# A change to a kernel

A Trainium2 kernel in Tile for eight cores. Each change is traced through the code before it is run; then its result is given, and at the end why.

## The inputs

From the reference program:

~~~python
D_MODEL = 1024
BATCH = 1
SEQ = 256
DEPTH = 2
N_HYB = (DEPTH + 1) // 2
N_REC = DEPTH // 2
NORM_EPS = 1e-6
CONV_K = 4
D_FF = 2816
D_SSM = D_MODEL
SSM_HEAD_DIM = 64
SSM_HEADS = D_SSM // SSM_HEAD_DIM
SSM_GROUPS = 2
SSM_STATE = 128
SSM_CONV_DIM = D_SSM + 2 * SSM_GROUPS * SSM_STATE
SSD_CHUNK = 128
FOX_HEAD_DIM = 128
FOX_HEADS = 8
D_FOX = FOX_HEADS * FOX_HEAD_DIM
Q_BLOCK = 128
HYB_IN = D_SSM + SSM_CONV_DIM + SSM_HEADS + 3 * D_FOX + FOX_HEADS
D_RNN = D_MODEL
RNN_BLOCKS = 8
RNN_BLOCK = D_RNN // RNN_BLOCKS
RG_LRU_C = 8.0
kernel_name = "hybrid_ssd_fox_rglru_macaron_sandwich"
~~~

The reference program's inputs, by name, type and shape, before any split over the cores:

~~~text
x: bfloat16 [1, 256, 1024]
norm_g: bfloat16 [2, 6, 1024]
ffn_w_in: bfloat16 [2, 2, 1024, 5632]
ffn_w_out: bfloat16 [2, 2, 2816, 1024]
hyb_w_in: bfloat16 [1, 1024, 5656]
ssm_conv_w: bfloat16 [1, 4, 1536]
ssm_conv_b: bfloat16 [1, 1536]
ssm_dt_bias: bfloat16 [1, 16]
ssm_a_log: bfloat16 [1, 16]
ssm_d: bfloat16 [1, 16]
ssm_norm_g: bfloat16 [1, 1024]
fox_b_f: bfloat16 [1, 8]
hyb_w_out: bfloat16 [1, 2048, 1024]
rec_w_in: bfloat16 [1, 1024, 2048]
rec_conv_w: bfloat16 [1, 4, 1024]
rec_conv_b: bfloat16 [1, 1024]
rec_w_a: bfloat16 [1, 8, 128, 128]
rec_b_a: bfloat16 [1, 1024]
rec_w_x: bfloat16 [1, 8, 128, 128]
rec_b_x: bfloat16 [1, 1024]
rec_lambda: bfloat16 [1, 1024]
rec_w_out: bfloat16 [1, 1024, 1024]
~~~

## The kernel

This version passes the check below. Parts that the changes do not touch are left out, as marked.

~~~python
import contextlib
import numpy as np
import concourse.bass as bass
from concourse import mybir
BF = mybir.dt.bfloat16
F32 = mybir.dt.float32
ALU = mybir.AluOpType
ACT = mybir.ActivationFunctionType
AX = mybir.AxisListType
ALL = ("core_a", "core_b", "hbm")
P = 128
NC = 8
NT = 128
TS = NT // NC
D = 1024
DC = 8
# ... lines 17 to 20 left out
def input_shard_spec():
    return {
# ... lines 23 to 32 left out
        "ssm_dt_bias": (None, ALL),
        "ssm_a_log": (None, ALL),
        "ssm_d": (None, ALL),
        "fox_b_f": (None, ALL),
    }
def kernel(tc, ins, outs):
    nc = tc.nc
# ... lines 40 to 60 stand in the diff
        tc.sbuf_pool(name="wk", bufs=2) as K,
        tc.psum_pool(name="ps", bufs=1) as PS,
# ... lines 63 to 77 stand in the diff
        nc.scalar.dma_start(out=cbt[:], in_=cb_d[:, :])
        nc.scalar.dma_start(out=xtok[1][:], in_=ins["x"][0, P:2 * P, :])
        nc.scalar.preload_act_table_set("natural_log_exp_and_others")
        pid_s = nc.sync.partition_id()
        nc.sync.dma_start(out=gst[:], in_=ins["norm_g"].rearrange("l j (c d) -> (l j c) d", d=P))
        ident = cbt[:, 0:128]
        ones = cbt[:, 128:256]
        maskU = cbt[:, 256:384]
        sel = cbt[:, 384:400]
# ... lines 87 to 89 left out
        def queue_load(dst, src, first):
            todo.append((dst, src, first))
        def load_now(n):
            for _ in range(n):
                dst, src, _f = todo.pop(0)()
                nc.sync.dma_start(out=dst, in_=src)
        def load_after(gate, n):
            for _ in range(n):
                dst, src, first = todo.pop(0)()
                nc.gpsimd.tensor_copy(out=first, in_=gate)
                nc.sync.dma_start(out=dst, in_=src)
        def queue_ffn(i):
# ... lines 102 to 104 left out
            def lin(g):
                if g == 0:
                    t = W.tile([P, DC, 2, FP], BF, name=f"win{i}", tag="win", bufs=2)
# ... lines 108 to 110 left out
                return t[:, :, g, 0:FF], src[:, :, bass.ds(pid_s * FF + g * 2816, FF)], t[0:1, 0, g, 0:1]
            def lout(k):
                if k == 0:
                    o = W.tile([P, 3, D], BF, name=f"wout{i}", tag="wout", bufs=2)
# ... lines 115 to 123 left out
        for h in range(2):
            nc.sync.dma_start(out=xown[h * TS:(h + 1) * TS, :], in_=ins["x"][0, bass.ds(pid_s * TS + h * P, TS), :])
        pid_g = nc.gpsimd.partition_id()
        grp = pid_s // 4
        grg = pid_g // 4
        pst = st([16, P], BF, "pst")
# ... lines 130 to 139 stand in the diff
            nc.gpsimd.dma_start(out=pst[12 + j:13 + j, :], in_=cbias[:, bass.ds(offs[j], P)])
        nc.gpsimd.dma_start(out=pst[15:16, :], in_=ins["ssm_norm_g"][:, :])
        nc.sync.dma_start(out=pstr[0:4, :], in_=ins["rec_conv_w"][0])
        for j, n in enumerate(("rec_conv_b", "rec_b_a", "rec_b_x", "rec_lambda")):
            nc.sync.dma_start(out=pstr[4 + j:5 + j, :], in_=ins[n][:, :])
# ... lines 145 to 156 stand in the diff
        nc.sync.dma_start(out=hwin[:, :, 1, :], in_=hw[:, :, bass.ds(grp * P + 2048, P)])
        nc.sync.dma_start(out=hwin[:, :, 2, :], in_=hw[:, :, bass.ds(grp * P + 2304, P)])
        wdf = W.tile([P, DC, 3], BF, name="wdf")
        nc.sync.dma_start(out=wdf[:, :, 0:2], in_=hw[:, :, bass.ds(pid_s * 2 + 2560, 2)])
        nc.sync.dma_start(out=wdf[:, :, 2:3], in_=hw[:, :, bass.ds(pid_s + 5648, 1)])
        hwout = W.tile([P, 2, D], BF, name="hwout")
        def simple(dst, src, first):
            todo.append(lambda: (dst, src, first))
        simple(hwin[:, :, 3, :], hw[:, :, bass.ds(pid_s * P, P)], hwin[0:1, 0, 3, 0:1])
        for j in range(3):
            simple(hwin[:, :, 4 + j, :], hw[:, :, bass.ds(pid_s * P + 2576 + 1024 * j, P)], hwin[0:1, 0, 4 + j, 0:1])
        for j in range(2):
            simple(hwout[:, j, :], ins["hyb_w_out"][0, bass.ds(pid_s * P + 1024 * j, P), :], hwout[0:1, j, 0:1])
        queue_ffn(1)
        queue_ffn(2)
        rwin = W.tile([P, DC, 2, P], BF, name="rwin")
        rsrc = ins["rec_w_in"][0].rearrange("(c p) f -> p c f", p=P)
        for j in range(2):
            simple(rwin[:, :, j, :], rsrc[:, :, bass.ds(pid_s * P + 1024 * j, P)], rwin[0:1, 0, j, 0:1])
        rwa = W.tile([P, 2, P], BF, name="rwa")
        simple(rwa[:, 0, :], ins["rec_w_a"][0, 0], rwa[0:1, 0, 0:1])
        simple(rwa[:, 1, :], ins["rec_w_x"][0, 0], rwa[0:1, 1, 0:1])
        rwout = W.tile([P, D], BF, name="rwout")
        simple(rwout[:], ins["rec_w_out"][0], rwout[0:1, 0:1])
        queue_ffn(3)
        release = {
            (0, "a", 0): 2, (0, "a", 1): 2, (0, "g", 0): 2,
            (1, "x", 0): 2, (1, "x", 1): 2,
            (1, "a", 0): 1, (1, "a", 1): 1, (1, "g", 0): 2, (1, "g", 1): 1,
            (2, "a", 0): 1, (2, "a", 1): 3,
# ... lines 187 to 198 stand in the diff
                s = cc.sems[sem_i[0]]
                sem_i[0] += 1
                inc = cc.remote_dma_broadcast_einops(dst, src, remote_sem=s, **pat)
                cc.wait_inc(s, inc, acquire=[dst])
            epsc = st([P, 1], F32, "epsc")
            nc.vector.memset(epsc[:], EPS)
            coef = [st([P, 3, TS], F32, f"coef{h}") for h in range(2)]
            for h in range(2):
                nc.vector.memset(coef[h][:, 0, :], 1.0)
            def sigmoid_neg_ln(dst, src, gc):
                nc.vector.tensor_scalar(out=gc, in0=src, scalar1=-43.0, scalar2=None, op0=ALU.max)
                nc.scalar.activation(out=dst, in_=gc, func=ACT.Exp, scale=-1.0)
                nc.scalar.activation(out=dst, in_=dst, func=ACT.Ln, bias=1.0)
                nc.scalar.activation(out=dst, in_=dst, func=ACT.Exp, scale=-1.0)
            def warm(gate, n):
                t = mm_t(tag="y", bufs=2)
                for _ in range(n):
                    nc.tensor.matmul(t[:], ones, gate, start=True, stop=True)
            gps = PS.tile([P, 96], BF, name="gps", tag="ss", bufs=1)
            nc.tensor.transpose(gps[:], gst[:], ident[0:96, 0:96])
            gT = st([P, 12, DC], F32, "gT")
            nc.vector.tensor_copy(out=gT[:], in_=gps[:].rearrange("p (n c) -> p n c", c=DC))
            for l in range(2):
                for j in (1, 5):
                    n = l * 6 + j
                    nc.vector.tensor_scalar(out=gT[:, n, :], in0=gT[:, n, :], scalar1=0.5, scalar2=None, op0=ALU.mult)
            def gb(l, j, n):
                return gT[:, l * 6 + j, :].unsqueeze(2).to_broadcast([P, DC, n])
# ... lines 227 to 233 stand in the diff
                else:
                    nc.vector.scalar_tensor_tensor(out=junk[:], in0=xtok[h][:], scalar=1.0, in1=xtok[h][:], op0=ALU.mult, op1=ALU.mult, accum_out=ssum[:])
                r = kt([P, 1], F32, "r0")
                nc.scalar.activation(out=r[:], in_=ssum[:], func=ACT.Ln, scale=1.0 / D, bias=epsc[:])
                nc.scalar.activation(out=r[:], in_=r[:], func=ACT.Exp, scale=-0.5)
                dr = kt([P, P], BF, "dr")
                nc.vector.tensor_scalar(out=dr[:], in0=ident, scalar1=r[:], scalar2=None, op0=ALU.mult)
                xt = st([P, DC, P], BF, f"xn0_{h}")
                xps = [mm_t() for _ in range(2)]
                for c in range(DC):
                    nc.tensor.matmul(xps[c // 4][:, (c % 4) * P:(c % 4 + 1) * P], xtok[h][:, c * P:(c + 1) * P], dr[:], start=True, stop=True)
                nc.vector.tensor_tensor(out=xt[:, 0:4, :], in0=xps[0][:].rearrange("p (c t) -> p c t", c=4),
                                        in1=gT[:, 0, 0:4].unsqueeze(2).to_broadcast([P, 4, P]), op=ALU.mult)
                for c in range(4, 8):
                    nc.scalar.activation(out=xt[:, c, :], in_=xps[1][:, (c - 4) * P:(c - 3) * P], func=ACT.Copy, scale=gT[:, 0, c:c + 1])
                xn0.append(xt)
# ... lines 250 to 252 left out
            def carry(h, x, gnext):
                xres[h] = x
                g1 = kt([P, DC, TS], F32, f"xg1_{h}")
                nc.gpsimd.tensor_tensor(out=g1[:], in0=x[:], in1=gb(*gnext, TS), op=ALU.mult)
                xg1[h] = g1
                k = kt([P, DC, 3, TS], BF, f"stk{h}")
                nc.gpsimd.tensor_tensor(out=k[:, :, 0, :], in0=x[:], in1=x[:], op=ALU.mult)
                stk[h] = k
            def own_setup():
                xop = PS.tile([P, DC, 2 * TS], BF, name="xop", tag="ss", bufs=1)
                for c in range(DC):
                    nc.tensor.transpose(xop[:, c, :], xown[:, c * P:(c + 1) * P], ident[0:2 * TS, 0:2 * TS])
                for h in range(2):
                    t = kt([P, DC, TS], F32, f"xres{h}", bufs=2)
                    nc.vector.tensor_copy(out=t[:], in_=xop[:, :, h * TS:(h + 1) * TS])
                    carry(h, t, (0, 2))
            def act_in(s, h):
                if s == 0:
                    return lambda c: xn0[h][:, c, :]
                t = agr[s - 1][h]
                return lambda c: t[:, :, c * TS:(c + 1) * TS]
            last_mm = [None]
            pin = []
            def send(s, h, ys):
                o = snd[s % 2][h]
# ... lines 278 to 284 stand in the diff
                w, wo = win[i], wout[i]
                hT = kt([P, 3, P], BF, "hT")
                pss, gss = [], []
                for m in range(3):
                    ps = mm_t()
                    pss.append(ps)
                    for c in range(DC):
                        nc.tensor.matmul(ps[:, 0:P], w[:, c, 0, m * P:(m + 1) * P], xin(c), start=(c == 0), stop=(c == DC - 1))
                    gc = kt([P, P], F32, "tm", bufs=3)
                    sg = kt([P, P], F32, "th", bufs=3)
                    sigmoid_neg_ln(sg[:], ps[:, 0:P], gc[:])
                    gs = kt([P, P], F32, "h1", bufs=3)
                    nc.gpsimd.tensor_tensor(out=gs[:], in0=gc[:], in1=sg[:], op=ALU.mult)
                    gss.append(gs)
                for m in range(3):
                    for c in range(DC):
                        nc.tensor.matmul(pss[m][:, P:2 * P], w[:, c, 1, m * P:(m + 1) * P], xin(c), start=(c == 0), stop=(c == DC - 1))
                    nc.vector.tensor_tensor(out=hT[:, m, :], in0=gss[m][:], in1=pss[m][:, P:2 * P], op=ALU.mult)
                ys = [mm_t(tag="y", bufs=2) for _ in range(2)]
                for m, n in ((0, 0), (1, 0), (0, 1), (1, 1), (2, 0), (2, 1)):
                    last_mm[0] = nc.tensor.matmul(ys[n][:], hT[:, m, :], wo[:, m, n * 512:(n + 1) * 512], start=(m == 0), stop=(m == 2))
                send(s, h, ys)
            last_act = [None]
            xbs = [None, None]
# ... lines 309 to 316 stand in the diff
                nc.vector.tensor_tensor(out=yg[:], in0=yr[:], in1=gb(*gpost, TS), op=ALU.mult)
                s1 = PS.tile([P, TS], F32, name="s1", tag="ss", bufs=1)
                for c in range(DC):
                    nc.tensor.matmul(s1[:], ones, sq[:, c, :], start=(c == 0), stop=(c == DC - 1))
                last = gnext is None
                x = xres[h]
                cf_ = coef[h]
                ln1 = kt([P, TS], F32, "ln1")
                nc.scalar.activation(out=ln1[:], in_=s1[:], func=ACT.Ln, scale=1.0 / D, bias=epsc[:])
                nc.scalar.activation(out=cf_[:, 1, :], in_=ln1[:], func=ACT.Exp, scale=-0.5)
                r1 = cf_[:, 1, :].unsqueeze(1).to_broadcast([P, DC, TS])
                if last:
                    t = kt([P, DC, TS], F32, "t1")
                    nc.vector.tensor_tensor(out=t[:], in0=yg[:], in1=r1, op=ALU.mult)
                    xn = kt([P, DC, TS], BF, "xfin")
                    nc.vector.tensor_tensor(out=xn[:], in0=t[:], in1=x[:], op=ALU.add)
# ... lines 333 to 339 stand in the diff
                    nc.sync.dma_start(out=out[0, h * P:(h + 1) * P, :], in_=fin[h][:])
                    return
                k = stk[h]
                nc.scalar.activation(out=cf_[:, 2, :], in_=ln1[:], func=ACT.Exp, scale=-1.0)
                nc.vector.scalar_tensor_tensor(out=k[:, :, 1, :], in0=yg[:], scalar=2.0, in1=x[:], op0=ALU.mult, op1=ALU.mult)
                nc.scalar.activation(out=k[:, :, 2, :], in_=yg[:], func=ACT.Square)
                y1 = kt([P, DC, TS], F32, "yy1")
                nc.vector.tensor_tensor(out=y1[:], in0=yg[:], in1=gb(*gnext, TS), op=ALU.mult)
                s2 = PS.tile([P, 3, TS], F32, name="s2", tag="ss2", bufs=1)
                for c in range(DC):
                    nc.tensor.matmul(s2[:].rearrange("p k t -> p (k t)"), ones, k[:, c, :, :].rearrange("p k t -> p (k t)"), start=(c == 0), stop=(c == DC - 1))
                q = kt([P, 3, TS], F32, "q")
                nc.vector.tensor_tensor(out=q[:], in0=s2[:], in1=cf_[:], op=ALU.mult)
                v2 = kt([P, TS], F32, "v2")
                nc.vector.tensor_reduce(out=v2[:], in_=q[:].rearrange("p k t -> p t k"), axis=AX.X, op=ALU.add)
                t1 = kt([P, DC, TS], F32, "t1")
                nc.vector.tensor_tensor(out=t1[:], in0=y1[:], in1=r1, op=ALU.mult)
                nc.vector.tensor_tensor(out=t1[:], in0=t1[:], in1=xg1[h][:], op=ALU.add)
                r2 = kt([P, TS], F32, "r2")
                nc.scalar.activation(out=r2[:], in_=v2[:], func=ACT.Ln, scale=1.0 / D, bias=epsc[:])
                last_act[0] = nc.scalar.activation(out=r2[:], in_=r2[:], func=ACT.Exp, scale=-0.5)
                xb = kt([P, DC, TS], BF, "xb")
                nc.vector.tensor_tensor(out=xb[:], in0=t1[:], in1=r2[:].unsqueeze(1).to_broadcast([P, DC, TS]), op=ALU.mult)
                exch(agr[s][h][:], xb[:].rearrange("p c t -> p (c t)"), repeat="R p f -> S p R f")
                load_after(xb[0:1, 0, 0:1], release.get((s, "g", h), 0))
                xbs[h] = xb
                t = kt([P, DC, TS], F32, "t2")
                nc.gpsimd.tensor_tensor(out=t[:], in0=yg[:], in1=r1, op=ALU.mult)
                xn = kt([P, DC, TS], F32, f"xres{h}", bufs=2)
                nc.gpsimd.tensor_tensor(out=xn[:], in0=t[:], in1=x[:], op=ALU.add)
                if gnn is not None:
                    carry(h, xn, gnn)
                else:
                    xres[h] = xn
            for h in range(2):
                ffn_pre(0, 0, h)
            with contextlib.ExitStack() as stack:
# ... lines 377 to 385 stand in the diff
                pT = st([P, 24], F32, "pT")
# ... lines 387 to 399 stand in the diff
                dgs = st([P, 15, P], BF, "dgs")
                for j in range(15):
                    nc.vector.tensor_scalar(out=dgs[:, j, :], in0=ident, scalar1=pT[:, j:j + 1], scalar2=None, op0=ALU.mult)
# ... lines 403 to 410 stand in the diff
                nc.vector.memset(rbuf[:, 0:3], 0.0)
# ... lines 412 to 511 stand in the diff
                    for j in range(2):
                        nc.tensor.matmul(py[:], Xp[b][:, j, :], m[:, j, :], start=(n == 0), stop=(n == 2 * len(Ms) - 1))
                        n += 1
                y1 = kt([P, P], F32, "y1")
# ... lines 516 to 538 stand in the diff
                nc.vector.tensor_reduce(out=mx[:], in_=lg[:, 0:nk], axis=AX.X, op=ALU.max, negate=True)
                pe = kt([P, 2 * P], F32, "pe")
                rs = kt([P, 1], F32, "rs")
                nc.scalar.activation(out=pe[:, 0:nk], in_=lg[:, 0:nk], func=ACT.Exp, bias=mx[:], accum_out=rs[:])
                ri = kt([P, 1], F32, "ri")
                nc.vector.reciprocal(out=ri[:], in_=rs[:])
                pn = kt([P, 2 * P], BF, "pn")
                nc.vector.tensor_scalar(out=pn[:, 0:nk], in0=pe[:, 0:nk], scalar1=ri[:], scalar2=None, op0=ALU.mult)
                pt = PS.tile([P, 2 * P], BF, name="pt", tag="y", bufs=2)
                for b in range(h + 1):
                    nc.tensor.transpose(pt[:, b * P:(b + 1) * P], pn[:, b * P:(b + 1) * P], ident)
                pts = kt([P, 2 * P], BF, "pts")
                nc.vector.tensor_copy(out=pts[:, 0:nk], in_=pt[:, 0:nk])
                po = PS.tile([P, P], F32, name="po", tag="y", bufs=2)
                for b in range(h + 1):
# ... lines 554 to 570 stand in the diff
            wT = st([P, 2, P], F32, "wT")
            def rec_pre1(s, h):
                xin = act_in(s, h)
                ps = mm_t()
                for j in (1, 0):
                    for c in range(DC):
                        nc.tensor.matmul(ps[:, j * P:(j + 1) * P], rwin[:, c, j, :], xin(c), start=(c == 0), stop=(c == DC - 1))
                t0 = h * P
                nc.vector.tensor_copy(out=rbuf[:, 3 + t0:3 + t0 + P], in_=ps[:, P:2 * P])
                pc = mm_t()
                for k in range(4):
                    nc.tensor.matmul(pc[:, 0:P], dgr[:, k, :], rbuf[:, t0 + k:t0 + k + P], start=(k == 0), stop=False)
                nc.tensor.matmul(pc[:, 0:P], dgr[:, 4, :], ones, start=False, stop=True)
                xc = kt([P, P], BF, "xc")
                nc.vector.tensor_copy(out=xc[:], in_=pc[:, 0:P])
                pg = mm_t()
                for j in range(2):
                    nc.tensor.matmul(pg[:, j * P:(j + 1) * P], rwa[:, j, :], xc[:], start=True, stop=True)
                th = kt([P, 2, P], F32, "thr")
                for j in range(2):
                    set0.append(nc.scalar.activation(out=th[:, j, :], in_=pg[:, j * P:(j + 1) * P], func=ACT.Tanh, scale=0.5, bias=ph[:, 21 + j:22 + j]))
                tt = kt([P, P], F32, "tta")
                set0.append(nc.scalar.activation(out=tt[:], in_=th[:, 0, :], func=ACT.Tanh, scale=cl5[:, 1:2], bias=cl5[:, 1:2]))
                a = kt([P, P], F32, "aa")
                set0.append(nc.scalar.activation(out=a[:], in_=th[:, 0, :], func=ACT.Exp, scale=cl5[:, 0:1], bias=cl5[:, 0:1]))
                d1 = kt([P, P], F32, "d1")
# ... lines 597 to 600 left out
                ix = kt([P, P], F32, "ix")
                nc.vector.scalar_tensor_tensor(out=ix[:], in0=th[:, 1, :], scalar=1.0, in1=pc[:, 0:P], op0=ALU.add, op1=ALU.mult)
                x2 = kt([P, P], F32, "x2")
                nc.scalar.activation(out=x2[:], in_=ps[:, 0:P], func=ACT.Square)
                nc.vector.tensor_scalar(out=x2[:], in0=x2[:], scalar1=0.044715, scalar2=1.0, op0=ALU.mult, op1=ALU.add)
                x3 = kt([P, P], F32, "x3")
                nc.vector.tensor_tensor(out=x3[:], in0=x2[:], in1=ps[:, 0:P], op=ALU.mult)
                tg = kt([P, P], F32, "tg")
                set0.append(nc.scalar.activation(out=tg[:], in_=x3[:], func=ACT.Tanh, scale=float(np.sqrt(2.0 / np.pi))))
                g2 = kt([P, P], F32, "g2")
                nc.vector.scalar_tensor_tensor(out=g2[:], in0=tg[:], scalar=1.0, in1=ps[:, 0:P], op0=ALU.add, op1=ALU.mult)
                recs[h] = (a, ix, g2)
            def rec_root():
                sw = kt([P, 2, P], F32, "sw")
# ... lines 615 to 617 left out
            def rec_pre2(s, h):
                a, ix, g2 = recs[h]
                uu = kt([P, P], F32, "uu")
                nc.vector.tensor_tensor(out=uu[:], in0=ix[:], in1=recs["sw"][:, h, :], op=ALU.mult)
                nc.vector.tensor_tensor_scan(out=hsc[h][:], data0=a[:], data1=uu[:], initial=(0.0 if h == 0 else hsc[0][:, P - 1:P]), op0=ALU.mult, op1=ALU.add)
                hr = kt([P, P], BF, "hr")
                nc.vector.scalar_tensor_tensor(out=hr[:], in0=hsc[h][:], scalar=0.5, in1=g2[:], op0=ALU.mult, op1=ALU.mult)
                ys = [mm_t(tag="y", bufs=2) for _ in range(2)]
# ... lines 626 to 662 left out
~~~

## The check

Each version is built for the chip and then run in the instruction-level simulator with its race detector on. The run must end, and the outputs must be finite and agree with the reference within bounds. A version can fail by a data race, a semaphore race, a deadlock, NaN or inf, wrong values, a read of memory that it has not written, or a refusal by the build. The simulator fills memory that was never written with NaN and refuses most reads of bytes that still belong to an earlier tile. Tile gives a tile its slot at its first write; tiles of one tag take their slots in the order in which the code first writes them, while other ready work may be reordered; a deadlock over slots is found when the kernel is built.

## Change 1, to the kernel above

~~~diff
--- before.py
+++ after.py
@@ -40,21 +40,24 @@
     out = outs[0]
     import ml_dtypes
     idx = np.arange(P)
-    cb = np.zeros((P, 128 + 128 + 128 + TS), np.float32)
+    cb = np.zeros((P, 128 + 128 + 128 + TS + 128), np.float32)
     cb[:, 0:128] = np.eye(P)
     cb[:, 128:256] = 1.0
     cb[:, 256:384] = (idx[None, :] >= idx[:, None])
     cb[:, 384:400] = (idx[:, None] % TS == np.arange(TS)[None, :])
-    cf = np.zeros((P, 128 + 384), np.float32)
+    cf = np.zeros((P, 128 + 128 + 3), np.float32)
     cf[:, 0:128] = np.where(idx[None, :] <= idx[:, None], 0.0, NEG)
-    cf[:, 128:512] = 1.0
-    cf[:, 128] = cf[:, 256] = cf[:, 384] = 0.0
-    gmn = np.zeros((2, NC, 128), np.float32)
-    gmn[0, 0:4] = 1.0
-    gmn[1, 4:8] = 1.0
+    cb[:, 400:528] = (idx[None, :] % TS == idx[:, None] % TS) & (idx[None, :] // 64 == idx[:, None] // 64)
+    cf[:, 256:259] = (1.0, 1.0, -1.0)
+    c3 = np.zeros((3, 516), np.float32)
+    for j in range(3):
+        c3[j, j * P:(j + 1) * P] = 1.0
+    c3[:, 384:387] = np.eye(3)
+    c3[:, 387] = (1.0, 1.0, -1.0)
+    c3[:, 388:516] = 1.0
     cb_d = nc.inline_tensor(cb.astype(ml_dtypes.bfloat16), name="const_bf")
     cf_d = nc.inline_tensor(cf, name="const_f32")
-    gm_d = nc.inline_tensor(gmn, name="const_gm")
+    c3_d = nc.inline_tensor(c3, name="const_3")
     with (
         tc.sbuf_pool(name="wts", bufs=1) as W,
         tc.sbuf_pool(name="per", bufs=1) as S,
@@ -63,15 +66,15 @@
     ):
         def st(shape, dt, name):
             return S.tile(shape, dt, name=name)
-        one_buf = {"junk", "u", "au", "dtb", "thc", "sgc", "L1", "M1", "seg", "kb", "bc", "jk", "vt"}
-        shared_tag = {"aa": "thz", "tta": "zz", "d1": "gmk", "ix": "rg", "uu": "y2", "thr": "L",
-                      "tg": "y1", "g2": "jk2", "hr": "ysm", "xc": "sqy", "sw": "lg", "tm": "tm", "dr": "sqy"}
+        one_buf = {"junk", "L1", "M1", "seg", "bc", "vt"}
+        shared_tag = {"aa": "zc", "tta": "zz", "d1": "gmk", "ix": "gcx", "uu": "y2", "thr": "L", "x2": "sgx", "x3": "y1",
+                      "hr": "ysm", "xc": "sqy", "sw": "lg", "dr": "sqy"}
         def kt(shape, dt, name, bufs=None):
             return K.tile(shape, dt, name=name, tag=shared_tag.get(name, name), bufs=1 if name in one_buf and name not in shared_tag else bufs)
         def mm_t(dt=F32, n=512, tag="mm", bufs=3):
             return PS.tile([P, n], dt, name=tag, tag=tag, bufs=bufs)
         xtok = [st([P, D], BF, f"xtok{h}") for h in range(2)]
-        cbt = st([P, 400], BF, "cbt")
+        cbt = st([P, 528], BF, "cbt")
         gst = st([96, P], BF, "gst")
         xown = st([2 * TS, D], BF, "xown")
         nc.sync.dma_start(out=xtok[0][:], in_=ins["x"][0, 0:P, :])
@@ -130,10 +133,11 @@
         pstr = st([8, P], BF, "pstr")
         cw, cbias = ins["ssm_conv_w"], ins["ssm_conv_b"]
         offs = [pid_g * P, grg * P + 1024, grg * P + 1280]
-        hs = st([P, 5], BF, "hs")
-        nc.gpsimd.dma_start(out=hs[:, 0:2], in_=ins["ssm_dt_bias"][0].partition_broadcast(P))
-        nc.gpsimd.dma_start(out=hs[:, 2:3], in_=ins["fox_b_f"][0].partition_broadcast(P))
-        nc.gpsimd.dma_start(out=hs[:, 3:5], in_=ins["ssm_a_log"][0].partition_broadcast(P))
+        hs = st([P, 2], BF, "hs")
+        nc.gpsimd.dma_start(out=hs[:], in_=ins["ssm_a_log"][0].partition_broadcast(P))
+        bst = st([3, 1], BF, "bst")
+        nc.gpsimd.dma_start(out=bst[0:2, :], in_=ins["ssm_dt_bias"][0].rearrange("(a b) -> a b", b=1))
+        nc.gpsimd.dma_start(out=bst[2:3, :], in_=ins["fox_b_f"][0].rearrange("(a b) -> a b", b=1))
         for j in range(3):
             nc.gpsimd.dma_start(out=pst[4 * j:4 * j + 4, :], in_=cw[0, :, bass.ds(offs[j], P)])
         for j in range(3):
@@ -145,12 +149,12 @@
         dsk = st([P, 1], BF, "dsk")
         for j in range(2):
             nc.gpsimd.dma_start(out=dsk[64 * j:64 * j + 64, :], in_=ins["ssm_d"][0, j:j + 1].partition_broadcast(64))
-        cft = st([P, 512], F32, "cft")
+        cft = st([P, 259], F32, "cft")
         nc.sync.dma_start(out=cft[:], in_=cf_d[:, :])
         negm = cft[:, 0:128]
-        rmask = cft[:, 128:512]
-        gm = st([NC, P], F32, "gm")
-        nc.sync.dma_start(out=gm[:], in_=gm_d[bass.ds(grp, 1)].rearrange("g r p -> (g r) p"))
+        gmask = cbt[:, 400:528]
+        c3t = st([3, 516], F32, "c3t")
+        nc.sync.dma_start(out=c3t[:], in_=c3_d[:, :])
         hw = ins["hyb_w_in"][0].rearrange("(c p) f -> p c f", p=P)
         hwin = W.tile([P, DC, 7, P], BF, name="hwin")
         nc.sync.dma_start(out=hwin[:, :, 0, :], in_=hw[:, :, bass.ds(pid_s * P + 1024, P)])
@@ -187,12 +191,12 @@
             (3, "a", 0): 1, (3, "a", 1): 1, (3, "g", 0): 2,
         }
         NS = 6
-        snd = [[st([P, D], BF, f"snd{s}_{h}") for h in range(2)] for s in range(2)]
-        rcv = [[st([P, D], BF, f"rcv{s}_{h}") for h in range(2)] for s in range(NS)]
+        snd = [[st([P, D + 2 * s], BF, f"snd{s}_{h}") for h in range(2)] for s in range(2)]
+        rcv = [[st([P, D + 2 if s == 1 else D], BF, f"rcv{s}_{h}") for h in range(2)] for s in range(NS)]
+        rcvF = [st([P, D], BF, f"rcvF{h}") for h in range(2)]
         agr = [[st([P, NC, P], BF, f"agr{s}_{h}") for h in range(2)] for s in range(NS - 1)]
         fin = [st([P, D], BF, f"fin{h}") for h in range(2)]
-        sqr = [st([NC, P], F32, f"sqr{h}") for h in range(2)]
-        shared = [t[:] for r in rcv for t in r] + [t[:] for r in agr for t in r] + [t[:] for t in fin] + [t[:] for t in sqr]
+        shared = [t[:] for r in rcv for t in r] + [t[:] for r in agr for t in r] + [t[:] for t in fin] + [t[:] for t in rcvF]
         with tc.collective(replica_groups=[list(range(8))], shared_outs=shared, sems=4 * NS + 2) as cc:
             sem_i = [0]
             def exch(dst, src, **pat):
@@ -227,7 +231,7 @@
             xn0 = []
             warm(cbt[:, 0:128].unsqueeze(1).to_broadcast([P, 4, P]), 6)
             for h in range(2):
-                junk = kt([P, D], BF, "junk")
+                junk = snd[0][h]
                 ssum = kt([P, 1], F32, "ssum")
                 if h == 0:
                     nc.scalar.activation(out=junk[:], in_=xtok[h][:], func=ACT.Square, accum_out=ssum[:])
@@ -278,7 +282,7 @@
                 e0 = nc.vector.tensor_copy(out=o[:, 0:512], in_=ys[0][:])
                 e1 = nc.scalar.copy(out=o[:, 512:1024], in_=ys[1][:])
                 pin[:] = [last_mm[0], e0, e1]
-                exch(rcv[s][h][:], o[:], rearrange="R (S a) f -> S (R a) f")
+                exch(rcv[s][h][:], o[:, 0:D], rearrange="R (S a) f -> S (R a) f")
                 load_after(o[0:1, 0:1], release.get((s, "a", h), 0))
             def ffn_pre(s, i, h):
                 xin = act_in(s, h)
@@ -309,8 +313,21 @@
             def post(s, h, gpost, gnext, gnn):
                 rc = rcv[s][h]
                 yr = PS.tile([P, DC, TS], F32, name="yr", tag="yr", bufs=1)
-                for c in range(DC):
-                    nc.tensor.matmul(yr[:, c, :], rc[:, c * P:(c + 1) * P], sel, start=True, stop=True)
+                if s == 1:
+                    pgn = PS.tile([P, 1], F32, name="pgn", tag="ss", bufs=1)
+                    for k in range(2):
+                        nc.tensor.matmul(pgn[:], gmask, rc[:, D + k:D + k + 1], start=(k == 0), stop=(k == 1))
+                    rg = kt([P, 1], F32, "rgc")
+                    nc.scalar.activation(out=rg[:], in_=pgn[:], func=ACT.Ln, scale=1.0 / 512, bias=epsc[:])
+                    nc.scalar.activation(out=rg[:], in_=rg[:], func=ACT.Exp, scale=-0.5)
+                    selr = kt([P, TS], BF, "selr")
+                    nc.vector.tensor_scalar(out=selr[:], in0=sel, scalar1=rg[:], scalar2=None, op0=ALU.mult)
+                    for c in range(DC):
+                        nc.tensor.matmul(yr[:, c, :], rcvF[h][:, c * P:(c + 1) * P], sel, start=True, stop=False)
+                        nc.tensor.matmul(yr[:, c, :], rc[:, c * P:(c + 1) * P], selr[:], start=False, stop=True)
+                else:
+                    for c in range(DC):
+                        nc.tensor.matmul(yr[:, c, :], rc[:, c * P:(c + 1) * P], sel, start=True, stop=True)
                 sq = kt([P, DC, TS], BF, "sq")
                 nc.scalar.activation(out=sq[:], in_=yr[:], func=ACT.Square)
                 yg = kt([P, DC, TS], F32, "yg")
@@ -333,7 +350,7 @@
                     tp = PS.tile([TS, D], BF, name="tp", tag="yr", bufs=1)
                     for c in range(DC):
                         nc.tensor.transpose(tp[:, c * P:(c + 1) * P], xn[:, c, :], ident)
-                    ob = kt([P, D], BF, "xs0")[0:TS, :]
+                    ob = snd[0][h][0:TS, :]
                     nc.vector.tensor_copy(out=ob[:, 0:512], in_=tp[:, 0:512])
                     nc.scalar.copy(out=ob[:, 512:1024], in_=tp[:, 512:1024])
                     exch(fin[h][:], ob, repeat="R a f -> S (R a) f")
@@ -377,9 +394,9 @@
                 for i in pin:
                     stack.enter_context(tc.issue_after(i.ins))
                 own_setup()
-            Xp = acol = bias3 = cbuf = dcol = dgr = dgs = hsf = pT = ph = pps = rbuf = wdn = None
+            Xp = acol = b3 = cbuf = dcol = dgr = dgs = pT = ph = pps = rbuf = cl5 = None
             def mixer_setup():
-                nonlocal Xp, acol, bias3, cbuf, dcol, dgr, dgs, hsf, pT, ph, pps, rbuf, wdn
+                nonlocal Xp, acol, b3, cbuf, dcol, dgr, dgs, pT, ph, pps, rbuf, cl5
                 pps = PS.tile([P, 24], BF, name="pps", tag="ss", bufs=1)
                 nc.tensor.transpose(pps[:, 0:16], pst[:], ident[0:16, 0:16])
                 nc.tensor.transpose(pps[:, 16:24], pstr[:], ident[0:8, 0:8])
@@ -387,13 +404,11 @@
                 nc.vector.tensor_copy(out=pT[:], in_=pps[:])
                 ph = st([P, 24], F32, "ph")
                 nc.vector.tensor_scalar(out=ph[:], in0=pT[:], scalar1=0.5, scalar2=None, op0=ALU.mult)
-                hsf = st([P, 5], F32, "hsf")
-                nc.vector.tensor_copy(out=hsf[:], in_=hs[:])
-                bias3 = st([P, 3], F32, "bias3")
-                nc.vector.tensor_copy(out=bias3[:, 0:2], in_=hsf[:, 0:2])
-                nc.vector.tensor_scalar(out=bias3[:, 2:3], in0=hsf[:, 2:3], scalar1=-1.0, scalar2=None, op0=ALU.mult)
+                b3 = st([3, 1], F32, "b3")
+                nc.vector.tensor_tensor(out=b3[:], in0=bst[:], in1=c3t[:, 387:388], op=ALU.mult)
+                nc.vector.tensor_tensor(out=wdf[:], in0=wdf[:], in1=cft[:, 256:259].unsqueeze(1).to_broadcast([P, DC, 3]), op=ALU.mult)
                 acol = st([P, 2], F32, "acol")
-                nc.scalar.activation(out=acol[:], in_=hsf[:, 3:5], func=ACT.Exp)
+                nc.scalar.activation(out=acol[:], in_=hs[:], func=ACT.Exp)
                 nc.vector.tensor_scalar(out=acol[:], in0=acol[:], scalar1=-1.0, scalar2=None, op0=ALU.mult)
                 dcol = st([P, 1], F32, "dcol")
                 nc.vector.tensor_copy(out=dcol[:], in_=dsk[:])
@@ -403,8 +418,6 @@
                 dgr = st([P, 5, P], BF, "dgr")
                 for j in range(5):
                     nc.vector.tensor_scalar(out=dgr[:, j, :], in0=ident, scalar1=pT[:, 16 + j:17 + j], scalar2=None, op0=ALU.mult)
-                wdn = W.tile([P, DC, 1], BF, name="wdn")
-                nc.vector.tensor_scalar(out=wdn[:], in0=wdf[:, :, 2:3], scalar1=-1.0, scalar2=None, op0=ALU.mult)
                 cbuf = st([P, 3, 3 + 2 * P], BF, "cbuf")
                 nc.vector.memset(cbuf[:, :, 0:3], 0.0)
                 rbuf = st([P, 3 + 2 * P], BF, "rbuf")
@@ -412,100 +425,124 @@
                 Xp = [st([P, 2, P], BF, f"Xp{h}") for h in range(2)]
                 for h in range(2):
                     nc.vector.memset(Xp[h][:], 0.0)
+                lb = st([P, 3], F32, "lb")
+                nc.scalar.activation(out=lb[:, 0:1], in_=pT[:, 23:24], func=ACT.Abs)
+                nc.scalar.activation(out=lb[:, 0:1], in_=lb[:, 0:1], func=ACT.Exp, scale=-1.0)
+                nc.scalar.activation(out=lb[:, 0:1], in_=lb[:, 0:1], func=ACT.Ln, bias=1.0)
+                nc.vector.tensor_scalar(out=lb[:, 1:2], in0=pT[:, 23:24], scalar1=-1.0, scalar2=0.0, op0=ALU.mult, op1=ALU.max)
+                nc.vector.tensor_tensor(out=lb[:, 2:3], in0=lb[:, 0:1], in1=lb[:, 1:2], op=ALU.add)
+                cl5 = st([P, 2], F32, "cl5")
+                nc.vector.tensor_scalar(out=cl5[:, 0:1], in0=lb[:, 2:3], scalar1=-4.0, scalar2=None, op0=ALU.mult)
+                nc.vector.tensor_scalar(out=cl5[:, 1:2], in0=lb[:, 2:3], scalar1=4.0, scalar2=None, op0=ALU.mult)
             sx = [st([P, 3, P], BF, f"sx{h}") for h in range(2)]
             qk = [st([P, 2, P], BF, f"qk{h}") for h in range(2)]
             vn = [st([P, P], BF, f"vn{h}") for h in range(2)]
-            cum = [st([P, 3, P], F32, f"cum{h}") for h in range(2)]
-            ccol = [st([P, 2], F32, f"ccol{h}") for h in range(2)]
-            cl5 = st([P, 2], F32, "cl5")
+            cols = [st([P, 6], F32, f"cols{h}") for h in range(2)]
+            last0 = st([P, 3], F32, "last0")
+            cumf0 = st([P, P], F32, "cumf0")
+            sndF = xtok
+            sndS = snd[1]
             def hyb_pre(s, h):
                 xin = act_in(s, h)
-                def proj(ps, col, j):
+                t0 = h * P
+                def proj(o, j):
                     for c in range(DC):
-                        nc.tensor.matmul(ps[:, col * P:(col + 1) * P], hwin[:, c, j, :], xin(c), start=(c == 0), stop=(c == DC - 1))
-                pd = mm_t()
-                for j in range(3):
-                    for c in range(DC):
-                        nc.tensor.matmul(pd[:, j * P:(j + 1) * P], (wdf[:, c, j:j + 1] if j < 2 else wdn[:, c, :]).to_broadcast([P, P]), xin(c), start=(c == 0), stop=(c == DC - 1))
+                        nc.tensor.matmul(o, hwin[:, c, j, :], xin(c), start=(c == 0), stop=(c == DC - 1))
+                pd = PS.tile([3, P], F32, name="pd", tag="ss", bufs=1)
+                for c in range(DC):
+                    nc.tensor.matmul(pd[:], wdf[:, c, :], xin(c), start=(c == 0), stop=(c == DC - 1))
                 p1 = mm_t()
-                for j in range(3):
-                    proj(p1, j, j)
-                nu = 3 * P + (1 if h == 0 else 0)
-                u = kt([P, 3 * P + 1], F32, "u")
-                nc.vector.tensor_tensor(out=u[:, 0:3 * P].rearrange("p (j t) -> p j t", j=3), in0=pd[:, 0:3 * P].rearrange("p (j t) -> p j t", j=3),
-                                        in1=bias3[:].unsqueeze(2).to_broadcast([P, 3, P]), op=ALU.add)
-                if h == 0:
-                    nc.vector.tensor_scalar(out=u[:, 3 * P:nu], in0=pT[:, 23:24], scalar1=-1.0, scalar2=None, op0=ALU.mult)
-                au = kt([P, 3 * P + 1], F32, "au")
-                nc.vector.scalar_tensor_tensor(out=au[:, 0:nu], in0=u[:, 0:nu], scalar=-1.0, in1=u[:, 0:nu], op0=ALU.mult, op1=ALU.min)
-                nc.scalar.activation(out=au[:, 0:nu], in_=au[:, 0:nu], func=ACT.Exp)
-                nc.scalar.activation(out=au[:, 0:nu], in_=au[:, 0:nu], func=ACT.Ln, bias=1.0)
-                dtb = kt([P, 3 * P + 1], F32, "dtb")
-                nc.vector.scalar_tensor_tensor(out=dtb[:, 0:nu], in0=u[:, 0:nu], scalar=0.0, in1=au[:, 0:nu], op0=ALU.max, op1=ALU.add)
-                if h == 0:
-                    nc.vector.tensor_scalar(out=cl5[:, 0:1], in0=dtb[:, 3 * P:nu], scalar1=-4.0, scalar2=None, op0=ALU.mult)
-                    nc.vector.tensor_scalar(out=cl5[:, 1:2], in0=dtb[:, 3 * P:nu], scalar1=4.0, scalar2=None, op0=ALU.mult)
-                cm = cum[h]
-                nc.vector.tensor_tensor_scan(out=cm[:].rearrange("p j t -> p (j t)"), data0=rmask, data1=dtb[:, 0:3 * P], initial=0.0, op0=ALU.mult, op1=ALU.add)
-                dtc = kt([P, 2], F32, "dtc")
-                jk = kt([P, P], F32, "jk")
-                for j in range(2):
-                    nc.vector.scalar_tensor_tensor(out=jk[:], in0=dtb[:, j * P:(j + 1) * P], scalar=1.0, in1=ident, op0=ALU.mult, op1=ALU.mult, accum_out=dtc[:, j:j + 1])
-                    nc.vector.scalar_tensor_tensor(out=jk[:], in0=cm[:, j, :], scalar=1.0, in1=ident, op0=ALU.mult, op1=ALU.mult, accum_out=ccol[h][:, j:j + 1])
-                t0 = h * P
-                nc.scalar.copy(out=cbuf[:, :, 3 + t0:3 + t0 + P], in_=p1[:, 0:3 * P].rearrange("p (j t) -> p j t", j=3))
+                for j in (1, 2, 0):
+                    proj(p1[:, j * P:(j + 1) * P], j)
+                ab = kt([3, P], F32, "ab")
+                nc.scalar.activation(out=ab[:], in_=pd[:], func=ACT.Abs, bias=b3[:])
+                mx0 = kt([3, P], F32, "mx0")
+                nc.vector.tensor_scalar(out=mx0[:], in0=pd[:], scalar1=b3[:], scalar2=0.0, op0=ALU.add, op1=ALU.max)
+                nc.scalar.activation(out=ab[:], in_=ab[:], func=ACT.Exp, scale=-1.0)
+                nc.scalar.activation(out=ab[:], in_=ab[:], func=ACT.Ln, bias=1.0)
+                dt3 = kt([3, P], F32, "dt3")
+                nc.vector.tensor_tensor(out=dt3[:], in0=mx0[:], in1=ab[:], op=ALU.add)
+                cum3 = kt([3, P], F32, "cum3")
+                nc.vector.tensor_tensor_scan(out=cum3[:], data0=c3t[:, 388:516], data1=dt3[:], initial=0.0, op0=ALU.mult, op1=ALU.add)
+                nc.scalar.copy(out=cbuf[:, 1:3, 3 + t0:3 + t0 + P], in_=p1[:, P:3 * P].rearrange("p (j t) -> p j t", j=2))
+                nc.vector.tensor_copy(out=cbuf[:, 0, 3 + t0:3 + t0 + P], in_=p1[:, 0:P])
                 load_after(cbuf[0:1, 0, 3 + t0:4 + t0], release.get((s, "x", h), 0))
                 p2 = mm_t()
-                for j in range(4):
-                    proj(p2, j, 3 + j)
-                pc = mm_t()
-                for j in range(3):
-                    o = pc[:, j * P:(j + 1) * P]
+                def conv(o, j):
                     for k in range(4):
                         nc.tensor.matmul(o, dgs[:, 4 * j + k, :], cbuf[:, j, t0 + k:t0 + k + P], start=(k == 0), stop=False)
                     nc.tensor.matmul(o, dgs[:, 12 + j, :], ones, start=False, stop=True)
-                thc = kt([P, 3 * P], F32, "thc")
-                sgc = kt([P, 3 * P], F32, "sgc")
-                sigmoid_neg_ln(sgc[:], pc[:, 0:3 * P], thc[:])
-                nc.vector.tensor_tensor(out=sx[h][:].rearrange("p j t -> p (j t)"), in0=sgc[:], in1=thc[:], op=ALU.mult)
-                thz = kt([P, P], F32, "thz")
-                zz = kt([P, P], F32, "zz")
-                sigmoid_neg_ln(zz[:], p2[:, 0:P], thz[:])
-                nc.gpsimd.tensor_tensor(out=zz[:], in0=zz[:], in1=thz[:], op=ALU.mult)
+                proj(p2[:, P:2 * P], 4)
+                pcb = mm_t()
+                for j in (1, 2):
+                    conv(pcb[:, (j - 1) * P:j * P], j)
+                gcb = kt([P, 2 * P], F32, "gcb")
+                sgb = kt([P, 2 * P], F32, "sgb")
+                sigmoid_neg_ln(sgb[:], pcb[:, 0:2 * P], gcb[:])
+                nc.vector.tensor_tensor(out=sx[h][:, 1:3, :].rearrange("p j t -> p (j t)"), in0=sgb[:], in1=gcb[:], op=ALU.mult)
+                pcx = PS.tile([P, P], F32, name="pcx", tag="y", bufs=2)
+                conv(pcx[:], 0)
+                gcx = kt([P, P], F32, "gcx")
+                sgx = kt([P, P], F32, "sgx")
+                sigmoid_neg_ln(sgx[:], pcx[:], gcx[:])
+                nc.vector.tensor_tensor(out=sx[h][:, 0, :], in0=sgx[:], in1=gcx[:], op=ALU.mult)
+                pcum = mm_t()
+                for j in range(3):
+                    nc.tensor.matmul(pcum[:, j * P:(j + 1) * P], c3t[:, j * P:(j + 1) * P], cum3[:], start=True, stop=True)
+                pcol = PS.tile([P, 6], F32, name="pcol", tag="ss", bufs=1)
+                nc.tensor.matmul(pcol[:, 0:3], cum3[:], c3t[:, 384:387], start=True, stop=True)
+                nc.tensor.matmul(pcol[:, 3:6], dt3[:], c3t[:, 384:387], start=True, stop=True)
+                cl = cols[h]
+                nc.scalar.copy(out=cl[:], in_=pcol[:])
+                if h == 0:
+                    nc.vector.tensor_copy(out=last0[:], in_=pcum[:].rearrange("p (j t) -> p j t", t=P)[:, 0:3, P - 1])
+                    nc.scalar.copy(out=cumf0[:], in_=pcum[:, 2 * P:3 * P])
+                seg = kt([P, 2, P], F32, "seg")
+                for j in range(2):
+                    nc.vector.tensor_scalar(out=seg[:, j, :], in0=pcum[:, j * P:(j + 1) * P], scalar1=cl[:, j:j + 1], scalar2=0.0, op0=ALU.subtract, op1=ALU.max)
+                L = kt([P, 2, P], F32, "L")
+                for j in range(2):
+                    nc.scalar.activation(out=L[:, j, :], in_=seg[:, j, :], func=ACT.Exp, scale=acol[:, j:j + 1])
+                nk = (h + 1) * P
+                kb = kt([P, 2 * P], F32, "kb")
+                if h == 1:
+                    nc.gpsimd.tensor_copy(out=kb[:, 0:P], in_=cumf0[:])
+                    nc.vector.scalar_tensor_tensor(out=kb[:, P:2 * P], in0=pcum[:, 2 * P:3 * P], scalar=last0[:, 2:3], in1=negm, op0=ALU.add, op1=ALU.add)
+                    bc = kt([P, 2], F32, "bc")
+                    nc.vector.tensor_tensor(out=bc[:], in0=last0[:, 0:2], in1=cols[0][:, 0:2], op=ALU.subtract)
+                    nc.vector.tensor_tensor(out=bc[:], in0=bc[:], in1=acol[:], op=ALU.mult)
+                    L1 = kt([P, 2, P], F32, "L1")
+                    for j in range(2):
+                        nc.scalar.activation(out=L1[:, j, :], in_=pcum[:, j * P:(j + 1) * P], func=ACT.Exp, scale=acol[:, j:j + 1], bias=bc[:, j:j + 1])
+                else:
+                    nc.vector.tensor_tensor(out=kb[:, 0:P], in0=pcum[:, 2 * P:3 * P], in1=negm, op=ALU.add)
+                proj(p2[:, 2 * P:3 * P], 5)
+                proj(p2[:, 3 * P:4 * P], 6)
+                proj(p2[:, 0:P], 3)
                 nc.vector.tensor_copy(out=qk[h][:].rearrange("p j t -> p (j t)"), in_=p2[:, P:3 * P])
                 vt = kt([P, P], BF, "vt")
                 nc.scalar.copy(out=vt[:], in_=p2[:, 3 * P:4 * P])
-                pv = PS.tile([P, P], BF, name="pv", tag="y", bufs=2)
-                nc.tensor.transpose(pv[:], vt[:], ident)
-                nc.scalar.copy(out=vn[h][:], in_=pv[:])
+                zc = kt([P, P], F32, "zc")
+                zz = kt([P, P], F32, "zz")
+                sigmoid_neg_ln(zz[:], p2[:, 0:P], zc[:])
+                nc.gpsimd.tensor_tensor(out=zz[:], in0=zz[:], in1=zc[:], op=ALU.mult)
+                pg = mm_t()
+                for b in range(h + 1):
+                    nc.tensor.matmul(pg[:, b * P:(b + 1) * P], sx[b][:, 1, :], sx[h][:, 2, :], start=True, stop=True)
                 px = PS.tile([P, P], BF, name="px", tag="y", bufs=2)
                 nc.tensor.transpose(px[:], sx[h][:, 0, :], ident)
                 for j in range(2):
-                    nc.vector.tensor_scalar(out=Xp[h][:, j, 64 * j:64 * j + 64], in0=px[:, 64 * j:64 * j + 64], scalar1=dtc[:, j:j + 1], scalar2=None, op0=ALU.mult)
-                pg = mm_t()
-                for b in range(h + 1):
-                    nc.tensor.matmul(pg[:, b * P:(b + 1) * P], sx[b][:, 1, :], sx[h][:, 2, :], start=True, stop=True)
-                seg = kt([P, 2, P], F32, "seg")
-                for j in range(2):
-                    nc.vector.tensor_scalar(out=seg[:, j, :], in0=cm[:, j, :], scalar1=ccol[h][:, j:j + 1], scalar2=0.0, op0=ALU.subtract, op1=ALU.max)
-                L = kt([P, 2, P], F32, "L")
-                for j in range(2):
-                    nc.scalar.activation(out=L[:, j, :], in_=seg[:, j, :], func=ACT.Exp, scale=acol[:, j:j + 1])
+                    nc.vector.tensor_scalar(out=Xp[h][:, j, 64 * j:64 * j + 64], in0=px[:, 64 * j:64 * j + 64], scalar1=cl[:, 3 + j:4 + j], scalar2=None, op0=ALU.mult)
                 gmk = kt([P, P], F32, "gmk")
                 nc.vector.tensor_tensor(out=gmk[:], in0=pg[:, h * P:(h + 1) * P], in1=maskU, op=ALU.mult)
                 M = kt([P, 2, P], BF, "M")
                 nc.vector.tensor_tensor(out=M[:], in0=L[:], in1=gmk[:].unsqueeze(1).to_broadcast([P, 2, P]), op=ALU.mult)
-                Ms = [(h, M)]
+                Ms = []
                 if h == 1:
-                    bc = kt([P, 2], F32, "bc")
-                    nc.vector.tensor_tensor(out=bc[:], in0=cum[0][:, 0:2, P - 1], in1=ccol[0][:], op=ALU.subtract)
-                    nc.vector.tensor_tensor(out=bc[:], in0=bc[:], in1=acol[:], op=ALU.mult)
-                    L1 = kt([P, 2, P], F32, "L1")
-                    for j in range(2):
-                        nc.scalar.activation(out=L1[:, j, :], in_=cm[:, j, :], func=ACT.Exp, scale=acol[:, j:j + 1], bias=bc[:, j:j + 1])
                     M1 = kt([P, 2, P], BF, "M1")
                     nc.vector.tensor_tensor(out=M1[:], in0=L1[:], in1=pg[:, 0:P].unsqueeze(1).to_broadcast([P, 2, P]), op=ALU.mult)
                     Ms.append((0, M1))
+                Ms.append((h, M))
                 py = PS.tile([P, P], F32, name="py", tag="y", bufs=2)
                 n = 0
                 for b, m in Ms:
@@ -516,23 +553,16 @@
                 nc.vector.scalar_tensor_tensor(out=y1[:], in0=sx[h][:, 0, :], scalar=dcol[:], in1=py[:], op0=ALU.mult, op1=ALU.add)
                 y2 = kt([P, P], F32, "y2")
                 nc.vector.tensor_tensor(out=y2[:], in0=y1[:], in1=zz[:], op=ALU.mult)
+                ysm = kt([P, P], BF, "ysm")
+                nc.vector.tensor_scalar(out=ysm[:], in0=y2[:], scalar1=pT[:, 15:16], scalar2=None, op0=ALU.mult)
                 sqy = kt([P, P], BF, "sqy")
                 nc.scalar.activation(out=sqy[:], in_=y2[:], func=ACT.Square)
-                pr = PS.tile([1, P], F32, name="pr", tag="ss", bufs=1)
-                nc.tensor.matmul(pr[:], ones[:, 0:1], sqy[:], start=True, stop=True)
-                srow = kt([1, P], F32, "srow")
-                nc.vector.tensor_copy(out=srow[:], in_=pr[:])
-                exch(sqr[h][:], srow[:], repeat="R p f -> S (R p) f")
-                nk = (h + 1) * P
-                kb = kt([P, 2 * P], F32, "kb")
-                if h == 1:
-                    nc.vector.tensor_copy(out=kb[:, 0:P], in_=cum[0][:, 2, :])
-                    nc.vector.scalar_tensor_tensor(out=kb[:, P:2 * P], in0=cm[:, 2, :], scalar=cum[0][:, 2, P - 1:P], in1=negm, op0=ALU.add, op1=ALU.add)
-                else:
-                    nc.vector.tensor_tensor(out=kb[:, 0:P], in0=cm[:, 2, :], in1=negm, op=ALU.add)
                 pS = mm_t()
                 for b in range(h + 1):
                     nc.tensor.matmul(pS[:, b * P:(b + 1) * P], qk[h][:, 0, :], qk[b][:, 1, :], start=True, stop=True)
+                pv = PS.tile([P, P], BF, name="pv", tag="y", bufs=2)
+                nc.tensor.transpose(pv[:], vt[:], ident)
+                nc.scalar.copy(out=vn[h][:], in_=pv[:])
                 lg = kt([P, 2, P], F32, "lg")[:].rearrange("p b t -> p (b t)")
                 nc.vector.scalar_tensor_tensor(out=lg[:, 0:nk], in0=pS[:, 0:nk], scalar=float(128 ** -0.5), in1=kb[:, 0:nk], op0=ALU.mult, op1=ALU.add)
                 mx = kt([P, 1], F32, "mx")
@@ -554,17 +584,25 @@
                     nc.tensor.matmul(po[:], vn[b][:], pts[:, b * P:(b + 1) * P], start=(b == 0), stop=(b == h))
                 ob = kt([P, P], BF, "obh")
                 nc.scalar.copy(out=ob[:], in_=po[:])
-                pq = PS.tile([P, P], F32, name="pq", tag="ss", bufs=1)
-                nc.tensor.matmul(pq[:], gm[:], sqr[h][:], start=True, stop=True)
-                r = kt([P, P], F32, "rg")
-                nc.scalar.activation(out=r[:], in_=pq[:], func=ACT.Ln, scale=1.0 / 512, bias=epsc[:])
-                nc.scalar.activation(out=r[:], in_=r[:], func=ACT.Exp, scale=-0.5)
-                ysm = kt([P, P], BF, "ysm")
-                nc.vector.scalar_tensor_tensor(out=ysm[:], in0=y2[:], scalar=pT[:, 15:16], in1=r[:], op0=ALU.mult, op1=ALU.mult)
-                ys = [mm_t(tag="y", bufs=2) for _ in range(2)]
-                for m, n in ((0, 0), (0, 1), (1, 0), (1, 1)):
-                    nc.tensor.matmul(ys[n][:], (ob if m == 0 else ysm)[:], hwout[:, 1 - m, n * 512:(n + 1) * 512], start=(m == 0), stop=(m == 1))
-                send(s, h, ys)
+                ysS = [mm_t(tag="y", bufs=2) for _ in range(2)]
+                for n in range(2):
+                    nc.tensor.matmul(ysS[n][:], ysm[:], hwout[:, 0, n * 512:(n + 1) * 512], start=True, stop=True)
+                pr = PS.tile([P, 1], F32, name="pr", tag="ss", bufs=1)
+                nc.tensor.matmul(pr[:], sqy[:], ones[:, 0:1], start=True, stop=True)
+                o = sndS[h]
+                nc.vector.tensor_copy(out=o[:, 0:512], in_=ysS[0][:])
+                nc.scalar.copy(out=o[:, 512:1024], in_=ysS[1][:])
+                nc.vector.tensor_copy(out=o[:, D:D + 1], in_=pr[:])
+                nc.vector.tensor_tensor(out=o[:, D + 1:D + 2], in0=pr[:], in1=o[:, D:D + 1], op=ALU.subtract)
+                ysF = [mm_t(tag="y", bufs=2) for _ in range(2)]
+                for n in range(2):
+                    nc.tensor.matmul(ysF[n][:], ob[:], hwout[:, 1, n * 512:(n + 1) * 512], start=True, stop=True)
+                oF = sndF[h]
+                nc.vector.tensor_copy(out=oF[:, 0:512], in_=ysF[0][:])
+                nc.scalar.copy(out=oF[:, 512:1024], in_=ysF[1][:])
+                exch(rcv[s][h][:], o[:], rearrange="R (S a) f -> S (R a) f")
+                exch(rcvF[h][:], oF[:], rearrange="R (S a) f -> S (R a) f")
+                load_after(oF[0:1, 0:1], release.get((s, "a", h), 0))
             hsc = [st([P, P], F32, f"hsc{h}") for h in range(2)]
             recs = {}
             set0 = []
~~~

### Trace

1. The diff in order.
 - Constants: `cb` widens to 528 columns, `cf` becomes 259 wide, and `c3` [3, 516] replaces `gmn`.
 - Tags: `one_buf` and `shared_tag` are edited, and `cbt` is 528 wide.
 - Setup loads: `hs` is [P, 2], `bst` [3, 1] is new, `cft` is 259 wide, `gmask` and `c3t` are new, and `gm` goes.
 - Exchange buffers: `snd[1]` and `rcv[1]` are 1026 wide, `rcvF` replaces `sqr`, and `junk` and the final `ob` live in `snd[0]`.
 - `send`: sends `o[:, 0:D]`.
 - `post`: gains a branch for `s == 1` with `pgn` in tag `ss`.
 - `mixer_setup`: `b3`, scaled `wdf`, `lb` and `cl5`.
 - `hyb_pre`: dt on three partitions, `pcum`, `pcol`, reordered projections, two sends.

2. Are all columns of the constants in range? `cb[:, 400:528]` is filled before `cb_d` is made, although the line sits among the `cf` lines. `cf[:, 256:259]` fits 259. In `c3`, 3*128 = 384, the identity is 384:387, the sign column 387, and ones 388:516, which ends exactly at 516. `negm` reads columns 0:128. No name is read outside what was filled.

3. `bst`: rows 0:2 come from `ssm_dt_bias` and row 2 from `fox_b_f`. With 16 and 8 heads over eight cores these are 2 and 1 values, so [2, 1] and [1, 1] match. `b3` multiplies by (1, 1, -1), and `wdf` is multiplied in place by (1, 1, -1). Both old negations (`bias3` column 2 and `wdn`) are thus kept. All engine operands start at partition 0.

4. Semaphores: `sems=4 * NS + 2` = 26. Sends at six stages by two halves are 12, `agr` gives 5*2 = 10, `fin` 2, and `rcvF` 2 in place of `sqr`. The total is 26, so `cc.sems[sem_i[0]]` never overruns and none is reused. `rcvF` is in `shared`.

5. Do exchange widths agree? At s = 1, `o[:]` is 1026 and `rcv[1][h]` is 1026. `oF` is `xtok[h]`, 1024, against `rcvF` 1024. At s = 3 and 5, `snd[1]` is 1026 but `send` slices 0:1024 into 1024-wide receivers. Columns 1024 and 1025 at s = 1 are both written by VectorE before `exch`. Nothing unwritten is sent.

6. Reuse of buffers: `snd[0][h]` is scratch for the first square, then the s = 0 send, s = 2, s = 4, then the final `ob`. `xtok[h]` is read by the first matmuls and then overwritten by the `oF` copies. All are ordinary tile accesses whose write-after-read is tracked by the framework, including the sender's read as the source operand. No receive buffer is rewritten, because each `rcv[s][h]`, `agr[s][h]`, `fin[h]` and `rcvF[h]` is filled once.

7. Could two consecutive exchanges hang? Each core issues the send of `o`, waits for its arrivals, then sends `oF`. Neither source depends on what arrives at this stage, and every core follows the same order. The old mid-block dependence on `sqr` is gone. No cycle appears.

8. PSUM: tags `mm` 3, `y` 2, `ss` 1, `ss2` 1, `yr` 1 make 8 banks. First writes in `mm`: `p1`, `p2`, `pcb`, `pcum`, `pg`, `pS`. `pcum` can take `p1`'s bank after the two `cbuf` copies. `pg` is first written after `pcb` has been clamped and after `p2`'s last reader. `pS` follows, with `pcb` long released. Tag `y`: `pcx`, `px`, `py`, `pv`, `pt`, `po`, two `ysS`, two `ysF`; each third tile's predecessor has its reader earlier in the code. In `ss`, `pd`, `pcol` and `pr` follow one another, as do `pgn` and `s1` in `post`. No slot cycle.

9. Accumulation flags: `p2` holds groups at columns P:2P, then 2P:3P, 3P:4P, 0:P. The Trainium skill's PSUM page says that `first_mm` clears written-bits over the bank but not data. Each group is complete before the next starts, so earlier results stay. In `yr`, each c runs start then stop before c + 1 begins, and `pgn` is one two-matmul group. The sums hold.

10. Shapes of the new matmuls: `pd` has lhsT [128, 3] and 128 moving columns, giving [3, 128]. `pcum` has lhsT `c3t[:, j*P:...]` [3, 128] fp32 and rhs `cum3` [3, 128] fp32, so row j is broadcast. `pcol` gives [128, 3] twice, columns 0:3 cumulative and 3:6 dt; `Xp` uses `cl[:, 3 + j:4 + j]`, which is dt. `last0` reads columns 127, 255 and 383 of `pcum`, all inside the written 384.

11. Softplus: `ab` = ln(1 + exp(-|u|)) and `mx0` = max(u, 0), with the bias inside both, so the sum is right and cannot overflow. The scalar engine page lists abs as a filler function of every set. `cl5` forms softplus(-lambda) the same way, times -4 and 4, as before. The scan restarts at 0 for each half, as before. For h = 1, `L1` uses `last0 - cols[0]` times `acol`, and `kb` uses `cumf0` and `last0[:, 2:3]`; both were written in the h = 0 call. `kb`'s gpsimd copy reads SBUF only.

12. Is the deferred norm equal? `sqy` is [channel, token], so `pr` is [token, 1]. The high part is bf16 and the remainder goes in D + 1. After exchange row q = 16R + a. `gmask` joins rows with equal a and equal q // 64, which is four cores, 512 channels. `selr` scales row q of the SSM part only, while `rcvF` goes through plain `sel`. `hwout` block 0 meets `ysm` and block 1 meets `ob`, as before. The norm factor commutes with the projection; rounding `selr` to bf16 is small.

13. Pool tags: `aa` in `zc`, `ix` in `gcx` and `g2` in its own tag have two slots each, enough for both halves held in `recs`. `vt` has one slot, and its transpose precedes the next half's write. `x2`/`sgx`, `x3`/`y1` and `d1`/`gmk` match in shape. Space: new permanent bytes are about 1.3 KiB, while `u`, `au`, `dtb`, `thc`, `sgc`, `junk` and `xs0` leave the work pool. No growth to worry about.

14. `hyb_pre` no longer refreshes `pin` or `last_mm`, but the `issue_after` over `pin` comes before `hyb_pre` is called. The edge only points backwards. An earlier target cannot by itself close a cycle.

15. Weighing: no fault found. The riskiest new access is `post` reading `rc[:, D + k:D + k + 1]`, closed by the two writes to `o[:, D:D + 2]` and the full-width `exch`. What stays uncertain is the builder's handling of 1026-element rows and the unseen lines. The forecast is a pass.

Verdict before the run: it passes the check (chance of passing: 80 in 100).

### Result

The version passed the check.

## Why change 1 passed

A near version produced NaN or inf:

~~~text
concourse.bass_interp.WorkerFailure: Worker process crashed during simulation: 4 (exit code 1)
Worker 4 raised bass_rust.NonfiniteError: snd1_0_169 has 1 nan elements, 0.0060916179337231965%
~~~

From that version to this one:

~~~diff
--- before.py
+++ after.py
@@ -41,5 +41,5 @@
     import ml_dtypes
     idx = np.arange(P)
-    cb = np.zeros((P, 128 + 128 + 128 + TS), np.float32)
+    cb = np.zeros((P, 128 + 128 + 128 + TS + 128), np.float32)
     cb[:, 0:128] = np.eye(P)
     cb[:, 128:256] = 1.0
@@ -48,5 +48,5 @@
     cf = np.zeros((P, 128 + 128 + 3), np.float32)
     cf[:, 0:128] = np.where(idx[None, :] <= idx[:, None], 0.0, NEG)
-    cf[:, 128:256] = (idx[None, :] % TS == idx[:, None] % TS) & (idx[None, :] // 64 == idx[:, None] // 64)
+    cb[:, 400:528] = (idx[None, :] % TS == idx[:, None] % TS) & (idx[None, :] // 64 == idx[:, None] // 64)
     cf[:, 256:259] = (1.0, 1.0, -1.0)
     c3 = np.zeros((3, 516), np.float32)
@@ -75,5 +75,5 @@
             return PS.tile([P, n], dt, name=tag, tag=tag, bufs=bufs)
         xtok = [st([P, D], BF, f"xtok{h}") for h in range(2)]
-        cbt = st([P, 400], BF, "cbt")
+        cbt = st([P, 528], BF, "cbt")
         gst = st([96, P], BF, "gst")
         xown = st([2 * TS, D], BF, "xown")
@@ -153,5 +153,5 @@
         nc.sync.dma_start(out=cft[:], in_=cf_d[:, :])
         negm = cft[:, 0:128]
-        gmask = cft[:, 128:256]
+        gmask = cbt[:, 400:528]
         c3t = st([3, 516], F32, "c3t")
         nc.sync.dma_start(out=c3t[:], in_=c3_d[:, :])
@@ -316,5 +316,6 @@
                 if s == 1:
                     pgn = PS.tile([P, 1], F32, name="pgn", tag="ss", bufs=1)
-                    nc.tensor.matmul(pgn[:], gmask, rc[:, D:D + 2].bitcast(F32), start=True, stop=True)
+                    for k in range(2):
+                        nc.tensor.matmul(pgn[:], gmask, rc[:, D + k:D + k + 1], start=(k == 0), stop=(k == 1))
                     rg = kt([P, 1], F32, "rgc")
                     nc.scalar.activation(out=rg[:], in_=pgn[:], func=ACT.Ln, scale=1.0 / 512, bias=epsc[:])
@@ -592,5 +593,6 @@
                 nc.vector.tensor_copy(out=o[:, 0:512], in_=ysS[0][:])
                 nc.scalar.copy(out=o[:, 512:1024], in_=ysS[1][:])
-                nc.vector.tensor_copy(out=o[:, 1024:1026].bitcast(F32), in_=pr[:])
+                nc.vector.tensor_copy(out=o[:, D:D + 1], in_=pr[:])
+                nc.vector.tensor_tensor(out=o[:, D + 1:D + 2], in0=pr[:], in1=o[:, D:D + 1], op=ALU.subtract)
                 ysF = [mm_t(tag="y", bufs=2) for _ in range(2)]
                 for n in range(2):
~~~

The riskiest place is the pair of extra columns that carry the sum of squares inside a bf16 send buffer. The near version wrote `o[:, 1024:1026].bitcast(F32)` from `pr`, which puts one fp32 value into two bf16 slots. The low slot is then just mantissa bits and can spell a bf16 NaN.

The message names `snd1_0_169` with one NaN, 0.0060916%. That is 1 in 16416, or 16 rows of 1026: one destination's slice under `rearrange="R (S a) f -> S (R a) f"`. The reader is likely the `exch` of `o[:]`. The message names no instruction. The lone element fits a low half.

The rule comes from the message: the simulator checks the tile's elements as the bf16 they are read as, whatever was meant by the bytes.

This version writes `o[:, D:D + 1]` as a rounded bf16 value and `o[:, D + 1:D + 2]` as `pr` minus it, so both slots are real finite numbers. The receiver adds them in one group, `start=(k == 0), stop=(k == 1)`, and so keeps most of the fp32 precision. How the near version would behave on a chip is not run.

The trace in hindsight. The forecast was right. Steps 5, 12 and 15 carried it: both extra columns are written before `exch`, and the group mask and deferred norm agree. Step 15 picked the right access but gave only that it is written and sent; it did not say that each column must be a valid bf16 number.

Step 7 is false: "waits for its arrivals, then sends `oF`". Here `cc.wait_inc` only declares the count and holds no engine; the second send does not access the acquired buffer, so it need not wait for arrivals. Its conclusion stands.

Step 6's claim that the sender's read is tracked was assumed, not shown by a printed line. Step 14 is wrong on one point: the old `hyb_pre` refreshed `pin` through `send`, but its printed matmuls never set `last_mm`, so no refresh of `last_mm` was lost. The pass settles, in the simulator, the doubt about 1026-element rows.

To carry over. When an fp32 value is packed into a bf16 buffer that is sent or read as bf16, check that each half is a valid finite bf16 number; a rounded value plus its remainder is, raw fp32 bits may not be.
